# Gate products of the long convolution shared between Vector and GpSimd, an earlier norm sum on the Tensor engine, and filler matmuls before the first queries

A Trainium2 kernel in raw Bass, reviewed for correctness before it was run.

## The reference

~~~python
import jax, jax.numpy as jnp
from jax import lax
import numpy as np
D_MODEL = 1024
BATCH = 1
SEQ = 512
DEPTH = 1
DEC_BATCH = 1
DEC_SEQ = 32
PAST_LEN = 512
CHUNK = 64
MIX_WIDTH = D_MODEL
WIDTH_A = MIX_WIDTH // 2
WIDTH_B = MIX_WIDTH - WIDTH_A
IN_COLS = 3 * WIDTH_A + 2 * WIDTH_B
CONV_A = 3
CONV_B = 31
N_KEYS = 128
N_EXPERTS = N_KEYS * N_KEYS
PEER_HEADS = 8
PEER_TOPK = 16
D_KEY = 128
PEER_BLOCK = 128
EPS = 1e-6
kernel_name = 'hymba_style_conv_hybrid_peer_stream_step'
def rmsnorm(x, g):
    xf = x.astype(jnp.float32)
    y = xf * lax.rsqrt(jnp.mean(xf * xf, axis=-1, keepdims=True) + EPS)
    return (y * g.astype(jnp.float32)).astype(x.dtype)
def layernorm(x, g, b):
    xf = x.astype(jnp.float32)
    mu = jnp.mean(xf, axis=-1, keepdims=True)
    xc = xf - mu
    y = xc * lax.rsqrt(jnp.mean(xc * xc, axis=-1, keepdims=True) + EPS)
    return (y * g.astype(jnp.float32) + b.astype(jnp.float32)).astype(x.dtype)
def causal_dwconv(hist, x, w):
    k = w.shape[0]
    xp = jnp.concatenate([hist.astype(x.dtype), x], axis=1)
    y = lax.conv_general_dilated(xp, w[:, None, :].astype(x.dtype), window_strides=(1,), padding='VALID',
                                 dimension_numbers=('NWC', 'WIO', 'NWC'), feature_group_count=x.shape[-1])
    return y, xp[:, -(k - 1):]
def token_mixers(xn, hist_a, hist_b, w_in, conv_a_w, conv_b_w, conv_b_b, conv_norm_g, conv_norm_b,
                 out_norm_a_g, out_norm_b_g, w_out):
    proj = jnp.einsum('bld,de->ble', xn, w_in)
    h_a, c_a, b_a, v_b, g_b = jnp.split(
        proj, [WIDTH_A, 2 * WIDTH_A, 3 * WIDTH_A, 3 * WIDTH_A + WIDTH_B], axis=-1)
    conv_out_a, new_a = causal_dwconv(hist_a, c_a * h_a, conv_a_w)
    y_a = rmsnorm(b_a * conv_out_a, out_norm_a_g)
    glu = v_b * jax.nn.sigmoid(g_b)
    conv_out_b, new_b = causal_dwconv(hist_b, glu, conv_b_w)
    z = jax.nn.silu(layernorm(conv_out_b + conv_b_b.astype(glu.dtype), conv_norm_g, conv_norm_b))
    y_b = rmsnorm(z, out_norm_b_g)
    y = jnp.einsum('ble,ed->bld', jnp.concatenate([y_a, y_b], axis=-1), w_out)
    return y, new_a, new_b
def peer_tokens(xt, w_q, sub_keys, u_experts, v_experts):
    q = jnp.einsum('td,de->te', xt, w_q).reshape(xt.shape[0], PEER_HEADS, 2, D_KEY)
    s = jnp.einsum('thpc,hpkc->thpk', q, sub_keys).astype(jnp.float32)
    s1, i1 = lax.top_k(s[:, :, 0], PEER_TOPK)
    s2, i2 = lax.top_k(s[:, :, 1], PEER_TOPK)
    cand = (s1[..., :, None] + s2[..., None, :]).reshape(xt.shape[0], PEER_HEADS, PEER_TOPK * PEER_TOPK)
    top_s, j = lax.top_k(cand, PEER_TOPK)
    e = (jnp.take_along_axis(i1, j // PEER_TOPK, axis=-1) * N_KEYS
         + jnp.take_along_axis(i2, j % PEER_TOPK, axis=-1))
    gate = jax.nn.softmax(top_s, axis=-1).astype(xt.dtype)
    u = jnp.take(u_experts, e, axis=0)
    v = jnp.take(v_experts, e, axis=0)
    act = jax.nn.gelu(jnp.einsum('td,thkd->thk', xt, u), approximate=False)
    return jnp.einsum('thk,thkd->td', gate * act, v)
def peer(xn, w_q, sub_keys, u_experts, v_experts):
    n, l, d = xn.shape
    t = n * l
    xt = xn.reshape(t, d)
    fn = lambda blk: peer_tokens(blk, w_q, sub_keys, u_experts, v_experts)
    if t % PEER_BLOCK == 0 and t > PEER_BLOCK:
        out = lax.map(fn, xt.reshape(t // PEER_BLOCK, PEER_BLOCK, d)).reshape(t, d)
    else:
        out = fn(xt)
    return out.reshape(n, l, d)
def trunk(x, hist_a, hist_b, norm_mix_g, w_in, conv_a_w, conv_b_w, conv_b_b, conv_norm_g, conv_norm_b,
          out_norm_a_g, out_norm_b_g, w_out, norm_ffn_g, w_q, sub_keys, u_experts, v_experts, final_norm_g):
    new_a, new_b = [], []
    for layer in range(DEPTH):
        y, ha, hb = token_mixers(rmsnorm(x, norm_mix_g[layer]), hist_a[layer], hist_b[layer], w_in[layer],
                                 conv_a_w[layer], conv_b_w[layer], conv_b_b[layer], conv_norm_g[layer],
                                 conv_norm_b[layer], out_norm_a_g[layer], out_norm_b_g[layer], w_out[layer])
        h = x + y
        x = h + peer(rmsnorm(h, norm_ffn_g[layer]), w_q[layer], sub_keys[layer], u_experts[layer], v_experts[layer])
        new_a.append(ha)
        new_b.append(hb)
    return rmsnorm(x, final_norm_g), jnp.stack(new_a), jnp.stack(new_b)
def setup_inputs(seed: int = 0) -> dict:
    key = jax.random.key(seed)
    ks = jax.random.split(key, 20)
    f32 = jnp.float32
    def nrm(k, shape, scale):
        return jax.random.normal(k, shape, f32) * scale
    def gain(k, shape):
        return 1.0 + 0.05 * jax.random.normal(k, shape, f32)
    return {
        'x_prompt': nrm(ks[0], (BATCH, SEQ, D_MODEL), 1.0),
        'x_sample': nrm(ks[1], (DEC_BATCH, DEC_SEQ, D_MODEL), 1.0),
        'cache_conv_a': nrm(ks[2], (DEPTH, DEC_BATCH, CONV_A - 1, WIDTH_A), 1.0),
        'cache_conv_b': nrm(ks[3], (DEPTH, DEC_BATCH, CONV_B - 1, WIDTH_B), 1.0),
        'norm_mix_g': gain(ks[4], (DEPTH, D_MODEL)),
        'w_in': nrm(ks[5], (DEPTH, D_MODEL, IN_COLS), D_MODEL ** -0.5),
        'conv_a_w': nrm(ks[6], (DEPTH, CONV_A, WIDTH_A), CONV_A ** -0.5),
        'conv_b_w': nrm(ks[7], (DEPTH, CONV_B, WIDTH_B), CONV_B ** -0.5),
        'conv_b_b': nrm(ks[8], (DEPTH, WIDTH_B), 0.02),
        'conv_norm_g': gain(ks[9], (DEPTH, WIDTH_B)),
        'conv_norm_b': nrm(ks[10], (DEPTH, WIDTH_B), 0.02),
        'out_norm_a_g': gain(ks[11], (DEPTH, WIDTH_A)),
        'out_norm_b_g': gain(ks[12], (DEPTH, WIDTH_B)),
        'w_out': nrm(ks[13], (DEPTH, MIX_WIDTH, D_MODEL), MIX_WIDTH ** -0.5),
        'norm_ffn_g': gain(ks[14], (DEPTH, D_MODEL)),
        'w_q': nrm(ks[15], (DEPTH, D_MODEL, PEER_HEADS * 2 * D_KEY), D_MODEL ** -0.5),
        'sub_keys': nrm(ks[16], (DEPTH, PEER_HEADS, 2, N_KEYS, D_KEY), D_KEY ** -0.5),
        'u_experts': nrm(ks[17], (DEPTH, N_EXPERTS, D_MODEL), D_MODEL ** -0.5),
        'v_experts': nrm(ks[18], (DEPTH, N_EXPERTS, D_MODEL), PEER_HEADS ** -0.5),
        'final_norm_g': gain(ks[19], (D_MODEL,)),
    }
def reference(x_prompt, x_sample, cache_conv_a, cache_conv_b, norm_mix_g, w_in, conv_a_w, conv_b_w, conv_b_b,
              conv_norm_g, conv_norm_b, out_norm_a_g, out_norm_b_g, w_out, norm_ffn_g, w_q, sub_keys,
              u_experts, v_experts, final_norm_g):
    zeros_a = jnp.zeros((DEPTH, x_prompt.shape[0], CONV_A - 1, WIDTH_A), x_prompt.dtype)
    zeros_b = jnp.zeros((DEPTH, x_prompt.shape[0], CONV_B - 1, WIDTH_B), x_prompt.dtype)
    y_prompt, conv_a_prompt, conv_b_prompt = trunk(
        x_prompt, zeros_a, zeros_b, norm_mix_g, w_in, conv_a_w, conv_b_w, conv_b_b, conv_norm_g, conv_norm_b,
        out_norm_a_g, out_norm_b_g, w_out, norm_ffn_g, w_q, sub_keys, u_experts, v_experts, final_norm_g)
    y_sample, conv_a_sample, conv_b_sample = trunk(
        x_sample, cache_conv_a, cache_conv_b, norm_mix_g, w_in, conv_a_w, conv_b_w, conv_b_b, conv_norm_g,
        conv_norm_b, out_norm_a_g, out_norm_b_g, w_out, norm_ffn_g, w_q, sub_keys, u_experts, v_experts,
        final_norm_g)
    return (y_prompt, y_sample, conv_a_prompt, conv_b_prompt, conv_a_sample, conv_b_sample)
_drawn_inputs = setup_inputs
def setup_inputs(seed=0):
    import zlib
    import numpy as np
    out = dict(_drawn_inputs(seed))
    spreads = {}
    factors = {'conv_norm_b': 3.316}
    for name, (base, spread) in spreads.items():
        noise = np.random.default_rng([zlib.crc32(name.encode()), seed]).standard_normal(out[name].shape)
        drawn = base * np.exp(spread * noise) if base else spread * noise
        out[name] = __import__('jax').numpy.asarray(drawn.astype(out[name].dtype))
    for name, factor in factors.items():
        out[name] = (out[name] * factor).astype(out[name].dtype)
    return out
~~~

## The kernel before

This version passed the check below.

Parts that the change does not touch are left out, as marked.

~~~python
from contextlib import ExitStack
import concourse.bass as bass
from concourse import mybir
F32 = mybir.dt.float32
F32R = mybir.dt.float32r
U32 = mybir.dt.uint32
I32 = mybir.dt.int32
F16 = mybir.dt.float16
ALU = mybir.AluOpType
ACT = mybir.ActivationFunctionType
AX_X = mybir.AxisListType.X
P = 128
D = 1024
KC = D // P
T_PROMPT, T_SAMPLE = 512, 32
T = T_PROMPT + T_SAMPLE
HALF = T // 2
WIDTH = 512
WC = WIDTH // P
TAPS_A, TAPS_B = 3, 31
HIST_A, HIST_B = TAPS_A - 1, TAPS_B - 1
PAD_A = 2 * HIST_A + T
PAD_B = 2 * HIST_B + T
HEADS, TOPK, NKEYS = 8, 16, 128
TILES = T // P
EPS = 1e-6
HALF_D = D // 2
SQ_X = KC
SQ_H = SQ_X + 3 * WC
SQ_Y = SQ_H + KC + 2
Y_PIECES = 4
XQ = KC
RING = 4
N_IN, N_OUT, N_Q = 5 * WC, KC, 2 * HEADS
N_U = NKEYS
N_V = NKEYS
GROUP = 16
GROUPS = N_V // GROUP
QUARTER = 4
QUARTERS = GROUP // QUARTER
GATE_PIECES = 3
OUTPUTS = 2 * KC
FIRST_OUT = N_IN
FIRST_Q = FIRST_OUT + N_OUT
FIRST_U = FIRST_Q + N_Q
FIRST_V = FIRST_U + N_U
N_UNITS = FIRST_V + N_V
GATE_UP = 2.0 ** 14
GATHERED = 160
DENSE = T - GATHERED
TILE_AT = tuple(t * P for t in range(TILES))
DTILES = TILES - 1
PACKED = GATHERED - P
PACKED_AT = T - PACKED
PARTS = P // PACKED
PACKED_HEADS = HEADS // PARTS
GT = 32
GTS = DENSE // GT
BATCH = 4
BATCHES = GT // BATCH
U_BEFORE = 17
U_AFTER = N_U // RING - U_BEFORE - GTS
LOW_LAP = FIRST_V // RING
WHOLE = HEADS * TOPK
SLOTS = WHOLE + PACKED_HEADS * TOPK
GATE_ROWS = TILES * HEADS + PACKED_HEADS
ROWS_RING = 8
EARLY_HEADS = 2
DOTS_FIRST = (0,) + 7 * (2,)
DOTS_DENSE = (0, 8) + 6 * (11,)
DOTS_PACKED = 8
DOTS_A_GROUP = 5
DOTS_EARLY = sum(DOTS_FIRST) + sum(DOTS_DENSE) + DOTS_PACKED
DOTS_BEFORE = DOTS_EARLY + GTS * DOTS_A_GROUP
FIRST_SUM, LAST_SUM = 3, N_V - 8
AHEAD = 3
MADE_AHEAD = AHEAD + 1
WARM_UP = 12
def value_slot(m):
    return (m + WHOLE) % SLOTS
def sums_until(v):
    return SLOTS * (min(max(v + 1, FIRST_SUM), LAST_SUM) - FIRST_SUM) // (LAST_SUM - FIRST_SUM)
FIRST_FETCH = FIRST_Q + 7
DOTS_AT = ((0, 0), (6, 0), (9, 4), (14, 14), (24, 22), (72, 88), (78, DOTS_EARLY),
           (N_Q + RING * U_BEFORE, DOTS_EARLY), (N_Q + RING * (U_BEFORE + GTS), DOTS_BEFORE), (N_Q + N_U - 2, SLOTS),
           (N_Q + N_U + RING, SLOTS))
def fetched_by(u):
    if u < FIRST_FETCH:
        return 0
    n = u - FIRST_Q - 3
    for (a, of_a), (b, of_b) in zip(DOTS_AT, DOTS_AT[1:]):
        if a <= n < b:
            return of_a + (of_b - of_a) * (n - a) // (b - a) + ROWS_RING
    return SLOTS + ROWS_RING
PARAMS = {}
N_PARAMS = 0
for _name, _n in (("mix_g", KC), ("ffn_g", KC), ("conv_a_w", WC * TAPS_A),
                  ("conv_b_w", WC * TAPS_B), ("conv_b_b", WC), ("conv_norm_g", WC), ("conv_norm_b", WC),
                  ("out_a_g", WC), ("out_b_g", WC), ("hist_a", WC * HIST_A), ("hist_b", WC * HIST_B)):
    PARAMS[_name] = N_PARAMS
    N_PARAMS += _n
CACHE_A = WC * 2 * HIST_A
N_CACHE = CACHE_A + WC * 2 * HIST_B
def build(nc, stream, x_t, params, sub_keys, u_rows, v_rows, final_g, y_dense, y_rows, caches):
    gates_dram = nc.dram_tensor("gates_dram", (GTS, P, NKEYS, GT), F32, kind="Internal").ap()
    acts_dram = nc.dram_tensor("acts_dram", (N_U // QUARTER, P, QUARTER * DENSE), F32, kind="Internal").ap()
    with ExitStack() as ctx:
        def sb_in(stack, name, shape, dt=F32):
            return stack.enter_context(nc.sbuf_tensor(name, shape, dt))
        def sb(name, shape, dt=F32):
            return sb_in(ctx, name, shape, dt)
        def sem(name):
            return ctx.enter_context(nc.semaphore(name))
# ... lines 114 to 211 left out
        ps_unit = ctx.enter_context(nc.psum_tensor("ps_unit", [P, 4, 512], F32))
        ps_misc = ctx.enter_context(nc.psum_tensor("ps_misc", [P, 4, 512], F32))
# ... lines 214 to 220 left out
        unit_done = sem("unit_done")
        act_took = sem("act_took")
        dve_took = sem("dve_took")
        consts_made = sem("consts_made")
# ... lines 225 to 228 left out
        late_out_done = sem("late_out_done")
        hid_made = sem("hid_made")
        sum_done = sem("sum_done")
        std_made = sem("std_made")
        sq_added = sem("sq_added")
        a_added = sem("a_added")
        silu_added = sem("silu_added")
        rstd_made = sem("rstd_made")
        nrm_made = sem("nrm_made")
        mov_hi_made = sem("mov_hi_made")
        mov_lo_made = sem("mov_lo_made")
        low_odd_made = sem("low_odd_made")
        in_scaled = sem("in_scaled")
        sigmoid_made = sem("sigmoid_made")
        pool_step = sem("pool_step")
        pad_a_made = sem("pad_a_made")
        taps_made = sem("taps_made")
        pads_ready = sem("pads_ready")
        conv_b_made = sem("conv_b_made")
        ya_made = sem("ya_made")
        centred = sem("centred")
        scaled_b = sem("scaled_b")
        silu_made = sem("silu_made")
        cache_made = sem("cache_made")
        cache_saved = sem("cache_saved")
        scores_done = sem("scores_done")
        scores_took = sem("scores_took")
        shifted = sem("shifted")
        exp_made = sem("exp_made")
        gate_made = sem("gate_made")
        turned = sem("turned")
        parts_made = sem("parts_made")
        hot_made = sem("hot_made")
        g_done = sem("g_done")
        g_took = sem("g_took")
        g_saved = [sem(f"g_saved{s}") for s in range(2)]
        act_saved = [sem(f"act_saved{s}") for s in range(2)]
# ... lines 266 to 333 left out
        def _(sp):
# ... lines 335 to 372 left out
            for j in range(2):
                load(first_value + 1, j, True)
            sp.wait_ge(act_took, N_IN + N_Q + N_U)
            sp.dma_start(gain_rows[:], final_g).then_inc(gain_in, 16)
            def value_group(pair_lap, s, quarters=QUARTERS, gates_too=True):
                group = 2 * pair_lap + s
                for q in range(quarters):
# ... lines 380 to 410 left out
        def _(pool):
            nc.gpsimd.memset(ones[:], 1.0).then_inc(consts_made, 1)
            nc.gpsimd.memset(eps[:], EPS).then_inc(consts_made, 1)
            nc.gpsimd.iota(iota_i[:], [[1, P]], base=0, channel_multiplier=0).then_inc(iota_made, 1)
            nc.gpsimd.memset(ident[:], 0.0).then_inc(ident_made, 1)
            pool.wait_ge(ident_made, 1)
            nc.gpsimd.affine_select(out=ident[:], in_=ident[:], compare_op=ALU.not_equal, fill=1.0, base=0,
                                    pattern=[[-1, P]], channel_multiplier=1).then_inc(ident_made, 1)
            def split_low(lap, j):
                pool.wait_ge(raw_in[j], 16 * (lap + 1))
                pool.wait_ge(hi_made, RING * lap + j + 1)
                if not (isinstance(lap, int) and lap == 0):
                    pool.wait_ge(unit_done, RING * (lap - 1) + j + 1)
                nc.gpsimd.tensor_tensor(w_lo[:, j, :], raw[:, j, :], w_hi[:, j, :].bitcast(F32),
                                        ALU.subtract).then_inc(lo_made, 1)
            steps = [0]
            def step(ins):
                ins.then_inc(pool_step, 1)
                steps[0] += 1
                pool.wait_ge(pool_step, steps[0])
            def times(out, a, b):
                return nc.gpsimd.tensor_tensor(out, a, b, ALU.mult)
            def plus(out, a, b):
                return nc.gpsimd.tensor_tensor(out, a, b, ALU.add)
            rstd_2 = std[:]
            pool.wait_ge(lo_made, 1)
            split_low(0, 1)
            for u in range(N_IN):
                if u == 0:
                    split_low(0, 2)
                    split_low(0, 3)
                    pool.wait_ge(rstd_made, 1)
                elif 1 < u < N_IN - 1:
                    split_low((u + 2) // RING, (u + 2) % RING)
                if u == 2:
                    step(times(rstd_2, rstd[:], rstd[:]))
                c, part = (u - 2 * WC) // 3, (u - 2 * WC) % 3
                pool.wait_ge(act_took, u + 1)
                if u == 0:
                    continue
                if u < 2 * WC:
                    times(proj[:, u], proj[:, u], rstd[:]).then_inc(in_scaled, 1)
                    continue
                h, cc, b = (proj[:, 2 * WC + 3 * c + n] for n in range(3))
                if part == 1:
                    step(times(h, h, rstd_2))
                    pool.wait_ge(pads_ready, 1)
                    times(pad_a[:, c, HIST_A:HIST_A + T_PROMPT], h[:, 0:T_PROMPT], cc[:, 0:T_PROMPT])
                    times(pad_a[:, c, 2 * HIST_A + T_PROMPT:PAD_A], h[:, T_PROMPT:T],
                          cc[:, T_PROMPT:T]).then_inc(pad_a_made, 1)
                if part == 2:
                    times(b, b, rstd[:]).then_inc(pool_step, 1)
                    pool.wait_ge(taps_made, c + 1)
                    taps = [tap_product(c, k) for k in range(TAPS_A)]
                    plus(taps[0], taps[0], taps[1]).then_inc(pool_step, 1)
                    steps[0] += 2
                    pool.wait_ge(pool_step, steps[0])
                    plus(h[:, 0:T_PROMPT], taps[0][:, 0:T_PROMPT], taps[2][:, 0:T_PROMPT])
                    step(plus(h[:, T_PROMPT:T], taps[0][:, HIST_A + T_PROMPT:], taps[2][:, HIST_A + T_PROMPT:]))
                    times(h, h, b).then_inc(ya_made, 1)
            def fetch(n):
                table, s = (u_rows, n) if n < SLOTS else (v_rows, value_slot(n - SLOTS))
                if n == 0:
                    pool.wait_ge(rows_turned, 2)
                if n <= WHOLE and n % TOPK == 0:
                    pool.wait_ge(expert_made, n // TOPK + 1)
                if n >= ROWS_RING:
                    pool.wait_ge(row_used, n - ROWS_RING + 1)
                nc.gpsimd.indirect_dma_start(
                    out=rows[:, n % ROWS_RING, :], out_offset=None, in_=table,
# ... lines 481 to 483 left out
            for u in range(N_IN + 1, FIRST_U):
# ... lines 485 to 487 left out
                if u == FIRST_Q + 2:
                    for a in range(2):
                        if a == 1:
                            split_low(u // RING, u % RING)
                        for k in range(1, KC, 2):
                            pool.wait_ge(mov_hi_made, (2 + a) * KC + k + 1)
                            pool.wait_ge(nrm_made, a * KC + k + 1)
                            nc.gpsimd.tensor_tensor(half(mov_lo[:, k], a), half(nrm[:, k], a),
                                                    half(mov_hi[:, k], a).bitcast(F32),
# ... lines 497 to 499 left out
                if u == FIRST_OUT + RING:
                    for c in range(1, WC):
                        pool.wait_ge(sq_made, SQ_X + 2 * WC + c + 1)
                        ins = plus(sq[:, 0], sq[:, 0], sq[:, c])
                        if c < WC - 1:
# ... lines 505 to 509 left out
                    fetch(fetched)
                    fetched += 1
            for n in range(fetched, 2 * SLOTS):
                fetch(n)
        @block.tensor
        def _(pe):
            def unit(lap, j, hi, lo):
                u = RING * lap + j
                pe.wait_ge(hi_made, u + 1)
                pe.wait_ge(lo_made, u + 1)
                out = unit_psum(j)
                for k in range(KC):
                    for n, (w, m) in enumerate(((w_hi, hi), (w_hi, lo), (w_lo, hi))):
                        for a in range(2):
                            last = nc.tensor.matmul(out[:, a, :], w[:, j, k * P:(k + 1) * P],
                                                    m[:, k, a * HALF:(a + 1) * HALF],
                                                    start=(k == 0 and n == 0), stop=(k == KC - 1 and n == 2))
                last.then_inc(unit_done, 1)
            def channel_sum(src, ks, chunks, to, n_sq=None):
                for k in ks:
                    if n_sq is not None:
                        pe.wait_ge(sq_made, n_sq + k + 1)
                    for a in range(2):
                        last = nc.tensor.matmul(sum_psum(to)[:, a, :], ones[:], src(k)[:, a * HALF:(a + 1) * HALF],
                                                start=(k == 0), stop=(k == chunks - 1))
                    if k == chunks - 1:
                        last.then_inc(sum_done, 1)
            def total(squares, n, last_made, to, halves_of=(0, 1)):
                for src, last_one in ((squares[:, 0], False), (squares[:, KC - 1], True)):
                    if last_one:
                        pe.wait_ge(*last_made)
                    else:
                        pe.wait_ge(sq_added, n)
                    for a in halves_of:
                        last = nc.tensor.matmul(sum_psum(to)[:, a, :], ones[:], half(src, a),
                                                start=not last_one, stop=last_one)
                last.then_inc(sum_done, 1)
            def first_units():
                def passes(j, w, m, k, first=False, last=False):
                    for a in range(2):
                        ins = nc.tensor.matmul(unit_psum(j)[:, a, :], w[:, j, k * P:(k + 1) * P], half(m[:, k], a),
                                               start=first, stop=last)
                    return ins
                pe.wait_ge(hi_made, 1)
                for k in range(KC):
                    pe.wait_ge(mov_hi_made, k + 1)
                    passes(0, w_hi, mov_hi, k, first=(k == 0))
                    if k > 0:
                        if k == 1:
                            pe.wait_ge(lo_made, 1)
                        passes(0, w_lo, mov_hi, k - 1)
                    pe.wait_ge(mov_lo_made, k + 1)
                    passes(0, w_hi, mov_lo, k)
                passes(0, w_lo, mov_hi, KC - 1, last=True).then_inc(unit_done, 1)
                pe.wait_ge(hi_made, 2)
                for k in range(KC):
                    passes(1, w_hi, mov_hi, k, first=(k == 0))
                    passes(1, w_hi, mov_lo, k)
                pe.wait_ge(lo_made, 2)
                for k in range(KC):
                    if k == 1:
                        square_sum(sq[:, KC - 1], sq_made, KC, False)
                    if k == KC - 2:
                        square_sum(sq[:, 0], sq_added, 1, True)
                    ins = passes(1, w_lo, mov_hi, k, last=(k == KC - 1))
                ins.then_inc(unit_done, 1)
            def square_sum(src, made, n, last_one):
                pe.wait_ge(made, n)
                for a in range(2):
                    ins = nc.tensor.matmul(sum_psum(0)[:, a, :], ones[:], half(src, a), start=not last_one, stop=last_one)
                if last_one:
                    ins.then_inc(sum_done, 1)
            pe.wait_ge(consts_made, 2)
            for n in range(WARM_UP):
                nc.tensor.matmul(unit_psum(0)[:, 0, 0:P], ones[:], ones[:], start=True, stop=True)
            first_units()
            for j in range(2, RING):
                pe.wait_ge(act_took, j - 1)
                unit(0, j, mov_hi, mov_lo)
            with pe.Fori(1, N_IN // RING) as lap:
                for j in range(RING):
                    pe.wait_ge(act_took, RING * lap + j - 1)
                    unit(lap, j, mov_hi, mov_lo)
            def out_unit(group, n):
# ... lines 594 to 598 left out
                for o in range(2):
# ... lines 600 to 605 left out
                    for k in range(WC):
# ... lines 607 to 609 left out
                        for m, (w, mov) in enumerate(((w_hi, mov_hi), (w_hi, mov_lo), (w_lo, mov_hi))):
                            for a in range(2):
                                at = (WC * o + k) * P
                                last = nc.tensor.matmul(out[:, a, :], w[:, j, at:at + P],
                                                        mov[:, WC * group + k, a * HALF:(a + 1) * HALF],
                                                        start=(k == 0 and m == 0), stop=(k == WC - 1 and m == 2))
                    last.then_inc(unit_done if o else out_half_done, 1)
            pe.wait_ge(conv_b_made, WC)
            channel_sum(lambda c: proj[:, 2 * c], range(WC), WC, 0)
            channel_sum(lambda c: sq[:, c], range(WC), WC, 1, SQ_X + WC - 1)
            pe.wait_ge(a_added, 1)
            pe.wait_ge(sq_made, SQ_X + 2 * WC)
            channel_sum(lambda n: sq[:, (WC, KC - 1)[n]], range(2), 2, 0)
            pe.wait_ge(act_took, N_IN)
            out_unit(0, 0)
            out_unit(0, 1)
# ... lines 626 to 634 left out
            for a in range(2):
                for o in range(2):
                    if a == 0:
                        pe.wait_ge(dve_took, OUTPUTS - 3 + o)
                    for k in range(WC):
                        for m, (w, mov) in enumerate(((w_hi, mov_hi), (w_hi, mov_lo), (w_lo, mov_hi))):
                            at = (WC * o + k) * P
                            last = nc.tensor.matmul(unit_psum(o)[:, a, :], w[:, RING - 1, at:at + P],
                                                    half(mov[:, WC + k], a),
                                                    start=(k == 0 and m == 0), stop=(k == WC - 1 and m == 2))
# ... lines 645 to 648 left out
            def first_queries():
                for a in range(2):
                    for j in range(2):
# ... lines 652 to 654 left out
                        for k in range(KC):
# ... lines 656 to 661 left out
                            for m, (w, mov) in enumerate(((w_hi, mov_hi), (w_hi, mov_lo), (w_lo, mov_hi))):
                                last = nc.tensor.matmul(unit_psum(j)[:, a, :], w[:, j, k * P:(k + 1) * P],
                                                        half(mov[:, k], a),
                                                        start=(k == 0 and m == 0), stop=(k == KC - 1 and m == 2))
                        if a == 1:
                            last.then_inc(unit_done, 1)
            def head_scores(head, s):
                pe.wait_ge(act_took, N_IN + 2 * head + 2)
                if not (isinstance(head, int) and head == 0):
                    pe.wait_ge(scores_took, head)
                for side in range(2):
                    for t, at in enumerate(TILE_AT):
                        nc.tensor.matmul(ps_misc[:, t // 2, (t % 2) * 256 + side * P:(t % 2) * 256 + side * P + P],
                                         q_ring[:, 2 * s + side, at:at + P], keys[:, 2 * head + side, :],
                                         start=True, stop=True)
                    part, at = (head % PARTS) * PACKED, (head // PARTS) * 2 * NKEYS + side * NKEYS
                    last = nc.tensor.matmul(ps_misc[part:part + PACKED, 2, at:at + NKEYS],
                                            q_ring[:, 2 * s + side, PACKED_AT:T], keys[:, 2 * head + side, :],
                                            start=True, stop=True)
                last.then_inc(scores_done, 1)
            first_queries()
            pe.wait_ge(ident_made, 2)
            pe.wait_ge(nrm_made, 2 * KC)
            for bank in (0, 2):
                for k in range(KC):
                    if bank == 2:
                        pe.wait_ge(packed_copied, 1)
                    tokens = nrm[:, k, DENSE:PACKED_AT] if bank == 0 else x_copies[:, k].rearrange("p g t -> p (g t)")
                    last = nc.tensor.transpose(ps_misc[:, bank + k // 4, (k % 4) * P:(k % 4 + 1) * P], tokens, ident[:])
                last.then_inc(rows_turned, 1)
            def q_unit(n):
                u = FIRST_Q + n
                pe.wait_ge(hi_made, u + 1)
                pe.wait_ge(lo_made, u + 1)
                for a in range(2):
                    if n == 2:
                        pe.wait_ge(act_took, N_IN + 1)
                    elif a == 0:
                        pe.wait_ge(q_half_took, n - 2)
                    else:
                        pe.wait_ge(act_took, N_IN + n)
                    for k in range(KC):
                        for m, (w, mov) in enumerate(((w_hi, mov_hi), (w_hi, mov_lo), (w_lo, mov_hi))):
                            last = nc.tensor.matmul(ps_unit[:, a, 0:HALF], w[:, u % RING, k * P:(k + 1) * P],
                                                    half(mov[:, k], a), start=(k == 0 and m == 0),
                                                    stop=(k == KC - 1 and m == 2))
# ... lines 708 to 721 left out
            def u_unit(lap, j):
                pe.wait_ge(act_took, N_IN + N_Q + RING * lap + j - 1)
                pe.wait_ge(hi_made, FIRST_U + RING * lap + j + 1)
                for n, (w, m) in enumerate(((w_hi, mov_hi), (w_hi, mov_lo), (w_lo, mov_hi))):
# ... lines 726 to 787 left out
            def value_unit(lap, j, opening=False):
                pe.wait_ge(hi_made, FIRST_V + RING * lap + j + 1)
                pe.wait_ge(prod_lo_made, RING * lap + j + 1)
                for t in range(DTILES):
                    if opening and t == DTILES - 1:
                        pe.wait_ge(act_took, N_IN + N_Q + N_U)
                    for m in (prod_hi, prod_lo):
                        for h in range(2):
                            value_half(j, t, h, m, w_hi, first=(opening and m is prod_hi))
                    if opening:
                        residual(t)
                wait_split(pe, FIRST_V // RING + lap, j, True)
                for t in range(DTILES):
                    for h in range(2):
# ... lines 802 to 809 left out
            for t, halves_done in ((0, (0, 1)), (1, (0, 1)), (2, (0,)), (2, (1,))):
                for j in range(RING):
                    if t == 0:
                        wait_split(pe, N_UNITS // RING - 1, j, True)
                        pe.wait_ge(prod_lo_made, N_V - RING + j + 1)
                    for m, w in ((prod_hi, w_hi), (prod_lo, w_hi), (prod_hi, w_lo)):
# ... lines 816 to 819 left out
        def _(act):
# ... lines 821 to 826 left out
            def take(lap, j, out, func=ACT.Copy):
                act.wait_ge(unit_done, RING * lap + j + 1)
                nc.scalar.activation(halves(out), unit_psum(j % RING), func).then_inc(act_took, 1)
            def root(n, to, scale):
                act.wait_ge(sum_done, n)
# ... lines 832 to 850 left out
            def gates_of(c):
                act.wait_ge(in_scaled, 2 * c + 1)
                nc.scalar.activation(proj[:, 2 * c + 1], proj[:, 2 * c + 1], ACT.Sigmoid).then_inc(sigmoid_made, 1)
            def taps_of(c):
                act.wait_ge(pad_a_made, c + 1)
# ... lines 856 to 859 left out
            def squares_a(c):
                act.wait_ge(ya_made, c + 1)
                nc.scalar.activation(sq[:, WC + c], proj[:, 2 * WC + 3 * c], ACT.Square).then_inc(sq_made, 1)
            def group_high(c, src, gain):
                nc.scalar.activation(mov_hi[:, c], src, ACT.Copy, scale=gain).then_inc(mov_hi_made, 1)
# ... lines 865 to 878 left out
            first_out = FIRST_OUT // RING
            act.wait_ge(act_took, N_IN)
            for c in range(WC - 1):
                group_high(c, proj[:, 2 * WC + 3 * c], par_col("out_a_g", c))
            for c in range(WC):
                act.wait_ge(centred, c + 1)
                nc.scalar.activation(sq[:, c], proj[:, 2 * c], ACT.Square).then_inc(sq_made, 1)
            act.wait_ge(ya_made, WC)
            group_high(WC - 1, proj[:, 2 * WC + 3 * (WC - 1)], par_col("out_a_g", WC - 1))
# ... lines 888 to 900 left out
            for c in range(WC):
                act.wait_ge(silu_made, c + 1)
                nc.scalar.activation(sq[:, c], proj[:, 2 * c + 1], ACT.Square).then_inc(sq_made, 1)
            for c in range(WC):
                group_high(WC + c, proj[:, 2 * c + 1], par_col("out_b_g", c))
# ... lines 906 to 940 left out
            def q_unit(n):
# ... lines 942 to 946 left out
                act.wait_ge(q_half_done, n - 1)
                nc.scalar.activation(q_ring[:, n % RING, 0:HALF], ps_unit[:, 0, 0:HALF], ACT.Copy).then_inc(q_half_took, 1)
                act.wait_ge(unit_done, FIRST_Q + n + 1)
                nc.scalar.activation(q_ring[:, n % RING, HALF:T], ps_unit[:, 1, 0:HALF], ACT.Copy).then_inc(act_took, 1)
            tokens = nrm[:, :, PACKED_AT:T].unsqueeze(2).broadcast_to([P, KC, PARTS, PACKED])
            nc.scalar.activation(x_copies[:], tokens, ACT.Copy).then_inc(packed_copied, 1)
# ... lines 953 to 955 left out
            for n in range(N_Q):
                q_unit(n)
                if n == 1:
                    act.wait_ge(act_took, N_IN + 2)
                    for m, dst in enumerate((x_rows, x_rows_x[:])):
                        act.wait_ge(rows_turned, m + 1)
# ... lines 962 to 965 left out
            def spill(lap, pair):
                act.wait_ge(act_took, N_IN + N_Q + RING * lap + 2 * pair + 2)
                dst = acts_dram[bass.ds(lap, 1), :, 2 * DENSE * pair:2 * DENSE * (pair + 1)].rearrange("a p t -> p (a t)")
                act.dma_start(dst, act_ring[:, 2 * pair:2 * pair + 2].rearrange("p e t -> p (e t)")
                              ).then_inc(act_saved[pair], 16)
            def u_unit(lap, j, first=False, between=None):
# ... lines 972 to 976 left out
                act.wait_ge(unit_done, FIRST_U + RING * lap + j + 1)
                nc.scalar.activation(act_ring[:, j], dense_psum(j), ACT.Gelu).then_inc(act_took, 1)
                if j % 2:
                    spill(lap, j // 2)
# ... lines 981 to 1066 left out
        def _(dve):
            count = {"n": 0, "loop": 0}
            def step(ins):
                ins.then_inc(dve_step, 1)
                count["n"] += 1
            def settle():
                dve.wait_ge(dve_step, count["n"] + count["loop"])
            def settle_for_max():
# ... lines 1075 to 1098 left out
            nc.vector.tensor_copy(pad_b[:, :, HIST_B + T_PROMPT:2 * HIST_B + T_PROMPT],
                                  par_col("hist_b", 0, WC * HIST_B).rearrange("p (c n) -> p c n", c=WC)
                                  ).then_inc(pads_ready, 1)
            for k in range(KC):
                dve.wait_ge(x_in[k * XQ // KC], 16)
# ... lines 1104 to 1109 left out
            for k in range(1, KC - 1):
                dve.wait_ge(sq_made, k + 1)
                settle()
                out = sum_psum(1) if k < KC - 2 else halves(sq[:, 0])
                ins = nc.vector.tensor_tensor(out, sum_psum(1), halves(sq[:, k]), ALU.add)
                if k < KC - 2:
                    step(ins)
            ins.then_inc(sq_added, 1)
            reciprocal(1, rstd[:])
            dve.wait_ge(pads_ready, 1)
            def conv_b(c):
                n = HIST_B + T
                def tap(k, at=0, m=n):
                    return pad_b[:, c, at + k:at + k + m], par_col("conv_b_w", c * TAPS_B + k)
                step(nc.vector.tensor_scalar(tap_sums[0], *tap(0), par_col("conv_b_b", c), ALU.mult, ALU.add))
                step(nc.vector.tensor_scalar(tap_sums[1], *tap(1), None, ALU.mult))
                for k in range(2, TAPS_B - 1):
                    x, w = tap(k)
                    dve.wait_ge(dve_step, count["n"] - 1)
                    step(nc.vector.scalar_tensor_tensor(out=tap_sums[k % 2], in0=x, scalar=w, in1=tap_sums[k % 2],
                                                        op0=ALU.mult, op1=ALU.add))
                dve.wait_ge(dve_step, count["n"] - 1)
                pieces = ((0, 0, T_PROMPT), (T_PROMPT + HIST_B, T_PROMPT, T_SAMPLE))
                for at, to, m in pieces:
                    x, w = tap(TAPS_B - 1, at, m)
                    last = nc.vector.scalar_tensor_tensor(out=proj[:, 2 * c, to:to + m], in0=x, scalar=w,
                                                          in1=tap_sums[0][:, at:at + m], op0=ALU.mult, op1=ALU.add)
                step(last)
                settle()
                for at, to, m in pieces:
                    last = nc.vector.tensor_tensor(proj[:, 2 * c, to:to + m], proj[:, 2 * c, to:to + m],
                                                   tap_sums[1][:, at:at + m], ALU.add)
                last.then_inc(conv_b_made, 1)
            for c in range(WC):
                if c == 0:
                    dve.wait_ge(act_took, 1)
                    dve.wait_ge(rstd_made, 1)
                    step(nc.vector.tensor_tensor(proj[:, 0], proj[:, 0], rstd[:], ALU.mult))
                    settle()
                else:
                    dve.wait_ge(in_scaled, 2 * c)
                dve.wait_ge(sigmoid_made, c + 1)
                nc.vector.tensor_tensor(pad_b[:, c, HIST_B:HIST_B + T_PROMPT], proj[:, 2 * c, 0:T_PROMPT],
                                        proj[:, 2 * c + 1, 0:T_PROMPT], ALU.mult)
                step(nc.vector.tensor_tensor(pad_b[:, c, 2 * HIST_B + T_PROMPT:PAD_B], proj[:, 2 * c, T_PROMPT:T],
                                             proj[:, 2 * c + 1, T_PROMPT:T], ALU.mult))
                settle()
                conv_b(c)
            for c in range(WC - 1):
                mov_low(KC + c, c, proj[:, 2 * WC + 3 * c], par_col("out_a_g", c))
            dve.wait_ge(sum_done, 2)
            for c in range(WC):
                nc.vector.scalar_tensor_tensor(out=halves(proj[:, 2 * c]), in0=sum_psum(0), scalar=-1.0 / WIDTH,
                                               in1=halves(proj[:, 2 * c]), op0=ALU.mult, op1=ALU.add).then_inc(centred, 1)
            for c in range(1, WC - 1):
                dve.wait_ge(sq_made, SQ_X + c + 1)
                ins = nc.vector.tensor_tensor(sq[:, WC], sq[:, WC], sq[:, WC + c], ALU.add)
                if c < WC - 2:
                    step(ins)
                    settle()
            ins.then_inc(a_added, 1)
            mov_low(KC + WC - 1, WC - 1, proj[:, 2 * WC + 3 * (WC - 1)], par_col("out_a_g", WC - 1))
            dve.wait_ge(pad_a_made, WC)
            for pad, hist, at in ((pad_a, HIST_A, 0), (pad_b, HIST_B, CACHE_A)):
                out = cache_out[:, at:at + WC * 2 * hist].rearrange("p (c s n) -> p c s n", c=WC, s=2)
                nc.vector.tensor_copy(out[:, :, 0, :], pad[:, :, T_PROMPT:T_PROMPT + hist])
                last = nc.vector.tensor_copy(out[:, :, 1, :], pad[:, :, 2 * hist + T - hist:2 * hist + T])
            last.then_inc(cache_made, 1)
            rstd_a, rstd_b, part = proj[:, 2 * WC + 1], proj[:, 2 * WC + 2], (proj[:, 2 * WC + 4], proj[:, 2 * WC + 5])
            def add_output(q, factor):
                n = FIRST_OUT + q // 2
# ... lines 1181 to 1185 left out
                step(nc.vector.tensor_tensor(out_psum(q), out_psum(q), halves(factor), ALU.mult))
                settle()
                dve.wait_ge(dve_took, q)
                nc.vector.tensor_tensor(halves(hid[:, k]), halves(hid[:, k]), out_psum(q), ALU.add).then_inc(dve_took, 1)
            reciprocal(2, rstd[:])
            dve.wait_ge(rstd_made, 2)
            dve.wait_ge(centred, WC)
            for c in range(WC):
                nc.vector.tensor_tensor(proj[:, 2 * c], proj[:, 2 * c], rstd[:], ALU.mult).then_inc(scaled_b, 1)
            reciprocal(3, rstd_a)
            dve.wait_ge(rstd_made, 3)
            for q in range(KC - 2):
                add_output(q, rstd_a)
            for c in range(WC):
                mov_low(KC + WC + c, WC + c, proj[:, 2 * c + 1], par_col("out_b_g", c))
            for q in range(KC - 2, KC):
                add_output(q, rstd_a)
# ... lines 1203 to 1252 left out
            LOWEST = -3.0e38
# ... lines 1254 to 1514 left out
def kernel(x_prompt, x_sample, cache_conv_a, cache_conv_b, norm_mix_g, w_in, conv_a_w, conv_b_w, conv_b_b,
# ... lines 1516 to 1547 left out
    ins = [nc.dram_tensor(name, a.shape, mybir.dt.from_np(a.dtype), kind="ExternalInput").ap()
           for name, a in arrays.items()]
    y_dense = nc.dram_tensor("y_dense", (DENSE, D), F32, kind="ExternalOutput").ap()
    y_rows = nc.dram_tensor("y_rows", (GATHERED, D), F32, kind="ExternalOutput").ap()
    caches = nc.dram_tensor("caches", (P, N_CACHE), F32, kind="ExternalOutput").ap()
# ... lines 1553 to 1561 left out
~~~

## The change

The Vector engine's chain of four long convolutions should start sooner and run without gaps. It now scales both inputs of chunk 0 and makes that chunk's product itself, while GpSimd makes the padded products of chunks 1 to 3 between its weight splits and signals each with `pad_b_made`. The Tensor engine closes the input norm's square sum earlier within unit 1. It also runs twelve throw-away matmuls while the second norm is finished, so that it stays busy until the first query matmuls.

~~~diff
--- before.py
+++ after.py
@@ -74,8 +74,9 @@
 DOTS_BEFORE = DOTS_EARLY + GTS * DOTS_A_GROUP
 FIRST_SUM, LAST_SUM = 3, N_V - 8
 AHEAD = 3
 MADE_AHEAD = AHEAD + 1
+BUSY_FFN = 12
 WARM_UP = 12
 def value_slot(m):
     return (m + WHOLE) % SLOTS
 def sums_until(v):
@@ -243,8 +244,10 @@
         pool_step = sem("pool_step")
         pad_a_made = sem("pad_a_made")
         taps_made = sem("taps_made")
         pads_ready = sem("pads_ready")
+        first_pad_made = sem("first_pad_made")
+        pad_b_made = sem("pad_b_made")
         conv_b_made = sem("conv_b_made")
         ya_made = sem("ya_made")
         centred = sem("centred")
         scaled_b = sem("scaled_b")
@@ -439,15 +442,25 @@
                 if u == 0:
                     split_low(0, 2)
                     split_low(0, 3)
                     pool.wait_ge(rstd_made, 1)
+                    pool.wait_ge(first_pad_made, 1)
                 elif 1 < u < N_IN - 1:
                     split_low((u + 2) // RING, (u + 2) % RING)
                 if u == 2:
                     step(times(rstd_2, rstd[:], rstd[:]))
+                if u in (5, 7, 9):
+                    n = (u - 3) // 2
+                    pool.wait_ge(sigmoid_made, n + 1)
+                    pool.wait_ge(in_scaled, 2 * n)
+                    pool.wait_ge(pads_ready, 1)
+                    times(pad_b[:, n, HIST_B:HIST_B + T_PROMPT], proj[:, 2 * n, 0:T_PROMPT],
+                          proj[:, 2 * n + 1, 0:T_PROMPT])
+                    times(pad_b[:, n, 2 * HIST_B + T_PROMPT:PAD_B], proj[:, 2 * n, T_PROMPT:T],
+                          proj[:, 2 * n + 1, T_PROMPT:T]).then_inc(pad_b_made, 1)
                 c, part = (u - 2 * WC) // 3, (u - 2 * WC) % 3
                 pool.wait_ge(act_took, u + 1)
-                if u == 0:
+                if u < 2:
                     continue
                 if u < 2 * WC:
                     times(proj[:, u], proj[:, u], rstd[:]).then_inc(in_scaled, 1)
                     continue
@@ -524,8 +537,11 @@
                             last = nc.tensor.matmul(out[:, a, :], w[:, j, k * P:(k + 1) * P],
                                                     m[:, k, a * HALF:(a + 1) * HALF],
                                                     start=(k == 0 and n == 0), stop=(k == KC - 1 and n == 2))
                 last.then_inc(unit_done, 1)
+            def keep_busy(out, times):
+                for n in range(times):
+                    nc.tensor.matmul(out, ones[:], ones[:], start=True, stop=True)
             def channel_sum(src, ks, chunks, to, n_sq=None):
                 for k in ks:
                     if n_sq is not None:
                         pe.wait_ge(sq_made, n_sq + k + 1)
@@ -568,9 +584,9 @@
                 pe.wait_ge(lo_made, 2)
                 for k in range(KC):
                     if k == 1:
                         square_sum(sq[:, KC - 1], sq_made, KC, False)
-                    if k == KC - 2:
+                    if k == 3:
                         square_sum(sq[:, 0], sq_added, 1, True)
                     ins = passes(1, w_lo, mov_hi, k, last=(k == KC - 1))
                 ins.then_inc(unit_done, 1)
             def square_sum(src, made, n, last_one):
@@ -678,8 +694,9 @@
                     last = nc.tensor.matmul(ps_misc[part:part + PACKED, 2, at:at + NKEYS],
                                             q_ring[:, 2 * s + side, PACKED_AT:T], keys[:, 2 * head + side, :],
                                             start=True, stop=True)
                 last.then_inc(scores_done, 1)
+            keep_busy(ps_unit[:, 0, 0:P], BUSY_FFN)
             first_queries()
             pe.wait_ge(ident_made, 2)
             pe.wait_ge(nrm_made, 2 * KC)
             for bank in (0, 2):
@@ -1141,20 +1158,21 @@
                                                    tap_sums[1][:, at:at + m], ALU.add)
                 last.then_inc(conv_b_made, 1)
             for c in range(WC):
                 if c == 0:
-                    dve.wait_ge(act_took, 1)
+                    dve.wait_ge(act_took, 2)
                     dve.wait_ge(rstd_made, 1)
+                    nc.vector.tensor_tensor(proj[:, 1], proj[:, 1], rstd[:], ALU.mult).then_inc(in_scaled, 1)
                     step(nc.vector.tensor_tensor(proj[:, 0], proj[:, 0], rstd[:], ALU.mult))
                     settle()
+                    dve.wait_ge(sigmoid_made, 1)
+                    nc.vector.tensor_tensor(pad_b[:, c, 2 * HIST_B + T_PROMPT:PAD_B], proj[:, 0, T_PROMPT:T],
+                                            proj[:, 1, T_PROMPT:T], ALU.mult)
+                    nc.vector.tensor_tensor(pad_b[:, c, HIST_B:HIST_B + T_PROMPT], proj[:, 0, 0:T_PROMPT],
+                                            proj[:, 1, 0:T_PROMPT], ALU.mult).then_inc(first_pad_made, 1)
+                    dve.wait_ge(first_pad_made, 1)
                 else:
-                    dve.wait_ge(in_scaled, 2 * c)
-                dve.wait_ge(sigmoid_made, c + 1)
-                nc.vector.tensor_tensor(pad_b[:, c, HIST_B:HIST_B + T_PROMPT], proj[:, 2 * c, 0:T_PROMPT],
-                                        proj[:, 2 * c + 1, 0:T_PROMPT], ALU.mult)
-                step(nc.vector.tensor_tensor(pad_b[:, c, 2 * HIST_B + T_PROMPT:PAD_B], proj[:, 2 * c, T_PROMPT:T],
-                                             proj[:, 2 * c + 1, T_PROMPT:T], ALU.mult))
-                settle()
+                    dve.wait_ge(pad_b_made, c)
                 conv_b(c)
             for c in range(WC - 1):
                 mov_low(KC + c, c, proj[:, 2 * WC + 3 * c], par_col("out_a_g", c))
             dve.wait_ge(sum_done, 2)
~~~

## The check

The check is the build for the chip, then a run in the instruction-level simulator with its race detector on. The run must end, and the outputs must be finite and agree with the reference within bounds. The ways it can end:

A. it passes
B. a data race: two accesses to the same memory (SBUF, PSUM or DRAM) that nothing orders, a PSUM bank conflict among them
C. a semaphore race: a wait that different increments can meet, or an increment or clear that is not ordered with a wait and can change what the wait sees
D. deadlock or hang: instructions wait on each other for ever, whether the build finds the cycle, the simulator stops, or the run times out
E. NaN or inf turns up in an output or on the way
F. wrong values: finite, but they differ from the reference by more than the check allows
G. a read of memory that was never written or still holds another tile's data, or an access out of bounds
H. the build refuses the kernel: no space, an operand or instruction that the hardware rules do not allow, or a check of the builder such as low-precision accumulation
I. the chip stops the program with an error

## The review, before the run

**`in_scaled`, now raised by two engines.** Before, GpSimd raised it for u = 1..7. Now Vector raises it for `proj[:, 1]` and GpSimd for u = 2..7, so the total is still 7. `gates_of(c)` waits for 2c+1, so 1 must mean Vector's increment. GpSimd cannot increment first. It waits for `first_pad_made`, which follows Vector's `sigmoid_made` wait, which follows ScalarE's wait on `in_scaled` 1. The increments are therefore totally ordered. GpSimd's waits for 2n (2, 4, 6) correspond to u = 2n.

**Deadlock around `first_pad_made`.** GpSimd blocks at u = 0 after the splits of units 1 to 3, and unit 0's split precedes those. Vector needs `act_took` 2 (units 0 and 1) and then the first sigmoid. PE can finish units 0 to 3 without GpSimd, so this closes if ScalarE reaches `gates_of(0)` no later than `take` of unit 3. That loop is not shown. The old kernel made `in_scaled` 1 available after `act_took` 2, so an early place is natural.

**GpSimd at u = 5, 7, 9.** It waits for `sigmoid_made` 2, 3, 4. These need `in_scaled` 3, 5, 7, raised at u = 3, 5, 7, all earlier in its own stream. Weights are split through unit u+2, so ScalarE has slack. At u = 9 `gates_of(3)` must precede `taps_of(0)`, because `pad_a_made` 1 comes later in the same trip. That is also the natural order.

**`pad_b` and `proj`.**
- Chunk 0: `proj[:, 0]` is settled, `proj[:, 1]` returns through `sigmoid_made`, and Vector waits for its own `first_pad_made`.
- Chunks 1 to 3: `pad_b_made` 1, 2, 3 match n = 1, 2, 3. The increment sits on the second of two in-order GpSimd instructions, a pattern already used for `pad_a_made`.
- GpSimd waits for `pads_ready`, so the history columns are ordered; the column ranges are the old ones.
- `conv_b(c)` overwrites `proj[:, 2 * c]` only after `pad_b_made` (for chunk 0, after `first_pad_made`). ScalarE's later writes to `proj[:, 2 * c + 1]` follow through Vector's `scaled_b`.

**`tap_sums`, where a `settle()` was dropped.** `conv_b(c)` ends with two adds that read `tap_sums[1]` and raise only `conv_b_made`. The next chunk formerly settled before its taps. Now it waits only for `pad_b_made`, then writes `tap_sums[0]` and `tap_sums[1]`. The pieces' reads of `tap_sums[0]` were settled. For `tap_sums[1]` this leaves a write after a read on the same in-order engine. No new value is read early, and the earlier adds start before the overwriting instruction. The Trainium skill's Vector engine page reports stale same-engine reads after writes, which is a different case. This is the least trusted place, because a strict detector could object.

**Vector step counts.** `count["n"]` falls with the removed `step` calls, and all shown waits are relative to it.

**Filler matmuls.** They write bank 0 of `ps_unit`, which Vector read as an output half. PE must sum the squares of `hid` before the queries can exist, and those squares need Vector's last reads. The only room for those sums after the last output matmuls is just before `first_queries` or inside it. The elided lines before it fit, so bank 0 should be free. Nothing reads the filler, and the first query matmul restarts with `start=(k == 0 and m == 0)`. The skill's PSUM page says such a start clears the written bits of that bank, and no accumulation is open there.

**Earlier square sum.** Its wait on `sq_added` moves from k = 6 to k = 3. Unit 1 completes only after k = 7 in either case, so no new dependency cycle appears. The first half still opens at k = 1, and `sum_psum(0)` is separate from the unit's accumulation.

**Numerics.** These are the same fp32 products on another engine.

Chances: A 68%, B 14%, C 4%, D 8%, E 1%, F 2%, G 1%, H 1%, I 1%.

Forecast: A

## The result

The version failed with a data race.

~~~text
RaceCondition: Single-core race (core 0)
WRITE(ps_misc) without proper synchronization with prior op READ(ps_misc) which is DVE instruction #57, but this WRITE is only synchronized with DVE instructions through #56.
Prior Instruction I-8579 : DVE TensorTensor wait:S[dve_step]>=37 out=[dt.float32@proj_set:[[10880, 128], [1, 512]]] in=[dt.float32@proj_set:[[10880, 128], [1, 512]], dt.float32@ps_misc_set+1024:[[2048, 128], [1, 512]]] op=AluOpType.add 
Current Instruction I-8583 : DVE TensorScalarPtr out=[dt.float32@ps_misc_set+1024:[[2048, 128], [1, 574]]] in=[dt.float32@pad_b_set+605:[[2416, 128], [1, 574]], dt.float32@par_set+60:[[300, 128], [1, 1]]] op0=AluOpType.mult reverse0=False op1=AluOpType.bypass reverse1=False apply_transpose=False is_tensor_scalar_addr=False is_scalar_tensor_tensor=False is_tensor_tensor_scan=False negate_second_output=False  update:S[dve_step]++1
~~~

## The repair

A later version passed the same check. Against the failing version:

~~~diff
--- before.py
+++ after.py
@@ -1166,18 +1166,19 @@
                     settle()
                     dve.wait_ge(sigmoid_made, 1)
                     nc.vector.tensor_tensor(pad_b[:, c, 2 * HIST_B + T_PROMPT:PAD_B], proj[:, 0, T_PROMPT:T],
                                             proj[:, 1, T_PROMPT:T], ALU.mult)
                     nc.vector.tensor_tensor(pad_b[:, c, HIST_B:HIST_B + T_PROMPT], proj[:, 0, 0:T_PROMPT],
                                             proj[:, 1, 0:T_PROMPT], ALU.mult).then_inc(first_pad_made, 1)
                     dve.wait_ge(first_pad_made, 1)
                 else:
                     dve.wait_ge(pad_b_made, c)
+                    dve.wait_ge(conv_b_made, c)
                 conv_b(c)
             for c in range(WC - 1):
                 mov_low(KC + c, c, proj[:, 2 * WC + 3 * c], par_col("out_a_g", c))
             dve.wait_ge(sum_done, 2)
             for c in range(WC):
                 nc.vector.scalar_tensor_tensor(out=halves(proj[:, 2 * c]), in0=sum_psum(0), scalar=-1.0 / WIDTH,
                                                in1=halves(proj[:, 2 * c]), op0=ALU.mult, op1=ALU.add).then_inc(centred, 1)
             for c in range(1, WC - 1):
                 dve.wait_ge(sq_made, SQ_X + c + 1)
~~~

## Why

**Which instructions these are.** The prior instruction is an add that reads 512 columns of `ps_misc` from offset 1024 and writes 512 columns of `proj` from offset 0. That is the first piece of the closing loop of `conv_b(0)`, whose second input is `tap_sums[1][:, at:at + m]`.

The steps that can be counted give its wait. There are 5 in the square sums, 1 for the scaling of `proj[:, 0]`, and 31 in `conv_b(0)` (taps 0 and 1, 28 middle taps, and `step(last)`). The total is 37, which matches `wait:S[dve_step]>=37`.

The current instruction reads `pad_b` from 605. `PAD_B` is 2·30 + 544 = 604, so this is chunk 1, tap 1. The parameter offset agrees: `conv_b_w` starts at 8 + 8 + 12 = 28, and 28 + 31 + 1 = 60. It writes 574 = `HIST_B + T` columns. It is `step(nc.vector.tensor_scalar(tap_sums[1], *tap(1), None, ALU.mult))` at c = 1.

**The fault.** Chunk 0's closing adds read `tap_sums[1]`, and chunk 1's tap 1 overwrites it. The only wait that Vector executes between them is this:

`dve.wait_ge(pad_b_made, c)`

At c = 1 that semaphore says that GpSimd finished its products. GpSimd's last word from Vector is `first_pad_made`, raised before `conv_b(0)` began, and the chain through `sigmoid_made` and `in_scaled` adds nothing later from Vector. Vector's newest wait on itself is therefore the `settle()` at 37. In code order it covers up to `step(last)`, the instruction just before the adds. That fits "only synchronized with DVE instructions through #56" with the read at #57.

The two adds raise only `conv_b_made`, on the second of them, and in the failing version only PE is shown to wait for it.

**What used to order it.** In the version before, Vector made the padded products itself. The second was a `step`, issued after the adds and followed by `settle()`. That settle guarded `pad_b`, and as a side effect its wait also lay past the adds. Moving the products to GpSimd kept the `pad_b` order through `pad_b_made` and lost the other one.

`tap_sums[0]` is not part of the fault. Its last readers are the two closing pieces, and the settle at 37 covers them.

**The repair.** One line removes the race:

`dve.wait_ge(conv_b_made, c)`

Chunks 0 to c−1 each raise `conv_b_made` once, so the value c is reached only when the second add of chunk c−1 is done. The first add precedes it in the same queue, and the passing run shows that the detector accepts this for both. The new line makes Vector wait for its own earlier instruction, so it adds no cycle. The line cures the fault: it makes the missing order real for c = 1, 2 and 3. The message names only the pair at c = 1, and the other two chunks have the same lines.

The rest of the change needed no repair. The filler matmuls, the earlier square sum, the shared `in_scaled` count and the GpSimd products all stay unchanged in the version that passed.

The evidence does not show whether the failing version would have given wrong values had it run on.

## On a chip

Nothing shown settles it. The same-engine harm that the Trainium skill's VectorE page reports is a stale read after a write, whereas here a write follows a read on an engine that the page on TensorE calls strict FIFO, and the code puts the second add and the whole tap 0 instruction between the two. Harm looks unlikely, so the objection may be the checker's alone, but no chip run is shown.

## The review in hindsight

The review named the cause and chose another letter. It found the dropped `settle()`, the adds that "raise only `conv_b_made`", and the overwrite of `tap_sums[1]`, called this the least trusted place, and still gave B 14% and forecast A.

The step that went wrong is "this leaves a write after a read on the same in-order engine", followed by "the earlier adds start before the overwriting instruction". That argues about whether values could go bad on the hardware. The check asks whether a wait orders the two accesses, and it was assumed without proof that issue order counts.

The code could have shown whether any wait did so. Listing Vector's waits between the adds and tap 1 leaves only `pad_b_made`. Tracing that back through GpSimd reaches `first_pad_made`, raised before `conv_b(0)`. No wait therefore covered the adds.

The rest held up: the `in_scaled` order, the `first_pad_made` chain, the `pad_b` order, the filler matmuls and the earlier square sum are all unchanged in the version that passed.

## What to carry to other kernels

When work moves from one engine to another, list every hazard that the deleted wait covered, including those on buffers that its own instruction never touched. For each reused scratch buffer, name the last reader and the wait that lies past it. In this run the race detector did not accept issue order on the Vector engine in place of that wait, even for a write after a read. A semaphore already raised by the last reader, as `conv_b_made` was here, can supply the order.
